# A change to a kernel

A Trainium2 kernel in raw Bass. Each change is traced through the code before it is run; then its result is given, and at the end why.

## The inputs

From the reference program:

~~~python
D_MODEL = 1024
BATCH = 1
SEQ = 1024
DEPTH = 1
RET_HEADS = 4
RET_DK = 64
RET_DV = 128
RET_QK = RET_HEADS * RET_DK
RET_V = RET_HEADS * RET_DV
CHUNK = 128
FOX_HEADS = 8
FOX_DH = 64
FOX_W = FOX_HEADS * FOX_DH
Q_BLOCK = 128
D_FF = -(-8 * D_MODEL // (3 * 256)) * 256
ROPE_BASE = 10000.0
EPS = 1e-6
IN_SIZES = (RET_QK, RET_QK, RET_V, RET_V, FOX_W, FOX_W, FOX_W, FOX_HEADS, D_MODEL, D_MODEL)
IN_COLS = sum(IN_SIZES)
ROPE_THETA = 10000.0
RMS_EPS = 1e-6
NEG_INF = -1e30
MLA_HEADS = 8
MLA_Q_RANK = 256
MLA_KV_RANK = 128
MLA_NOPE_DIM = 64
MLA_ROPE_DIM = 32
MLA_V_DIM = 64
MLA_QK_DIM = MLA_NOPE_DIM + MLA_ROPE_DIM
MLA_WIDTH = MLA_HEADS * MLA_V_DIM
DIL_CONFIGS = ((128, 1), (512, 4), (2048, 16))
DIL_GROUPS = len(DIL_CONFIGS)
DIL_HEADS_PER_GROUP = 8
DIL_HEAD_DIM = 64
DIL_HEADS = DIL_GROUPS * DIL_HEADS_PER_GROUP
DIL_QKV_WIDTH = DIL_HEADS * DIL_HEAD_DIM
DIL_WIDTH = DIL_HEADS_PER_GROUP * DIL_HEAD_DIM
IN_WIDTH = sum(IN_SPLITS)
def setup_inputs(seed=0):
    out = dict(first_inputs(seed))
    for name, value in second_inputs(seed + 1).items():
        if name != "x":
            out[name + "_2"] = value
    return out
def setup_inputs(seed=0):
    import zlib
    import numpy as np
    out = dict(_drawn_inputs(seed))
    spreads = {}
    factors = {'g_mix': 3.223,
     'g_ret_norm': 8.0,
     'g_fox_q': 8.0,
     'g_fox_k': 8.0,
     'g_ffn': 4.223,
     'attn_norm_g_2': 8.0,
     'b_gate_2': 22.437,
     'mla_q_norm_g_2': 8.0,
     'mla_kv_norm_g_2': 8.0,
     'final_norm_g_2': 2.669}
    for name, (base, spread) in spreads.items():
        noise = np.random.default_rng([zlib.crc32(name.encode()), seed]).standard_normal(out[name].shape)
        drawn = base * np.exp(spread * noise) if base else spread * noise
        out[name] = __import__('jax').numpy.asarray(drawn.astype(out[name].dtype))
    for name, factor in factors.items():
        out[name] = (out[name] * factor).astype(out[name].dtype)
    return out
~~~

## The kernel

This version passes the check below. Parts that the changes do not touch are left out, as marked.

~~~python
from contextlib import ExitStack
import numpy as np
import concourse.bass as bass
from concourse import mybir
F32 = mybir.dt.float32
F32R = mybir.dt.float32r
I32 = mybir.dt.int32
ACT = mybir.ActivationFunctionType
ALU = mybir.AluOpType
AX = mybir.AxisListType.X
P = 128
S = 1024
D = 1024
NT = S // P
KT = D // P
HALF = 512
D_FF = 2816
FT = D_FF // P
# ... lines 19 to 36 left out
        at, n = CONST[name]
# ... lines 38 to 68 left out
def weight_units(w):
    units = []
    def unit(*blocks):
        a = np.concatenate(blocks, 1)
        units.append(np.pad(a, ((0, 0), (0, HALF - a.shape[1]))))
# ... lines 74 to 90 left out
    def merge(parts, halves):
        def product(part, c):
            a, c0, n = part
            for k in range(0, n, 4):
                unit(*[rows(a, k + j, c0 + P * c, P) for j in range(4)])
        gate0, heads0, gate1, heads1 = parts
        for _ in range(halves):
            product(gate0, 0)
        product(gate1, 0)
        for c in range(KT):
            for part in ((gate0, gate1) if c + 1 < KT else ()):
# ... lines 102 to 119 stand in the diff
    uq, ukv = w["w_uq_2"][0], w["w_ukv_2"][0]
# ... lines 121 to 123 left out
    for what in AHEAD:
        if what == "qk":
            latent_head(0)
        elif what in ("v0", "v1"):
# ... lines 128 to 135 left out
    for h in range(8):
        blocks = [np.concatenate([rows(w2, k, C2[n] + 512 * g + 64 * h, 64) for n in ("q", "k")], 1)
                  for g in range(3) for k in range(KT)]
        blocks += [rows(w2, k, (C2["z_mla"] if h < 4 else C2["z_dil"]) + P * (h % 4), P) for k in range(KT)]
# ... lines 140 to 150 stand in the diff
        self.pos = {s: k + 1 for k, s in enumerate(steps)}
        assert len(self.pos) == self.per, "a step's name is not unique"
    def start(self, eng):
        if self.loops:
            eng.sem_inc(self.sem, self.per)
    def at(self, step, i=0):
        return i * self.per + (self.pos[step] + self.per if self.loops else self.pos[step])
    def did(self, ins, step):
        assert self.steps[self.n % self.per] == step, (step, self.steps[self.n % self.per])
        self.n += 1
        ins.then_inc(self.sem, 1)
    def wait(self, eng, step, i=0):
        eng.wait_ge(self.sem, self.at(step, i))
    def wait_before(self, eng, step, i=0):
        eng.wait_ge(self.sem, self.at(step, i) - self.per)
def flat(*parts):
    out = []
    for x in parts:
        out += [x] if isinstance(x, str) else list(x)
    return out
def build_two_blocks(nc, x, g_mix, b_forget, g_ret, g_fq, g_fk, g_ffn, pos, g_attn, b_gate,
                     g_mq, g_mkv, g_final, consts, stream, out, stop=None, dbg=None):
    root = ExitStack()
    with root:
        def sb(name, shape, dt=F32, scope=root):
            return scope.enter_context(nc.sbuf_tensor(name, shape, dt))
        def sem(name):
            return root.enter_context(nc.semaphore(name))
        def scratch(name, shape):
            return nc.dram_tensor(name, shape, F32, kind="Internal").ap()
        x_rows = x.rearrange("a (t p) d -> p (a t) d", p=P)
        out_rows = out.rearrange("a (t p) d -> p (a t) d", p=P)
        x1_dram = scratch("x1_dram", [P, NT, D])
# ... lines 184 to 189 stand in the diff
        wl = sb("wl", [P, 2, HALF], F32R)
        zeros = sb("zeros", [P, 1])
        hth = sb("hth", [P, KT, S], F32R)
        htl = sb("htl", [P, KT, S], F32R)
# ... lines 194 to 200 left out
        raw_in = [sem("raw_in0"), sem("raw_in1")]
        zero_set = sem("zero_set")
        w_hi, w_split, begun = sem("w_hi"), sem("w_split"), sem("units_begun")
# ... lines 204 to 221 left out
        def gemm_tokens(pe, units, n, u0, bank_free, line, steps, xh=hth, xl=htl, ready=None, tiles=range(NT), after=None, between=None):
            last = units[-1][-1]
# ... lines 224 to 258 left out
        def gemm_features(pe, blocks, u0, bank_free, line):
# ... lines 260 to 274 left out
        def feature_step(pe, u, k, bank, line, step, halves=(0, 1)):
# ... lines 276 to 278 left out
            for half in halves:
                for q, (w, a) in enumerate(((wh, hth), (wl, hth), (wh, htl))):
                    ins = nc.tensor.matmul(ps[:, bank + half, :], w[:, j, c:c + P], a[:, k, HALF * half:HALF * half + HALF],
                                           start=k == 0 and q == 0, stop=k == KT - 1 and q == 2)
                    if k % 4 == 0 and half == 0 and q == 0:
                        ins.then_inc(begun, 1)
            if k == KT - 1 and 1 in halves:
                line.did(ins, step)
        def feature_block(pe, u, bank, line, step, after=None):
            for k in range(KT):
                feature_step(pe, u, k, bank, line, step)
# ... lines 290 to 297 stand in the diff
                self.junk = sb(name + "_junk", [P, 2, HALF], F32, scope)
# ... lines 299 to 301 left out
                self.loaded, self.gain_in = [sem(f"{name}_loaded{t}") for t in range(NT if source is not None else 0)], sem(name + "_gain_in")
                ts = range(NT)
# ... lines 304 to 309 stand in the diff
                self.act_order = [("root", t) for t in ts] if final else [("root", 0), ("root", 1)] + (
                    [step for t in ts for step in (("root", t + 2), ("hi", t))][:-3] + [("hi", NT - 2), ("hi", NT - 1)] if whole else
                    [("root", 2), ("hi", 0), ("root", 3), ("hi", 1), ("hi", 2), ("hi", 3),
                     ("root", 4), ("root", 5), ("hi", 4), ("root", 6), ("hi", 5), ("root", 7), ("hi", 6), ("hi", 7)])
# ... lines 314 to 320 stand in the diff
                self.stored = sem(name + "_stored")
            def load_tile(self, act, t):
                act.dma_start(self.X[:, t, :], self.source[:, t, :]).then_inc(self.loaded[t], 16)
            def load(self, act):
                act.dma_start(self.G[:], self.gain.partition_broadcast(P)).then_inc(self.gain_in, 16)
            def tile_loaded(self, act, c, t):
                act.wait_ge(self.loaded[t], 16)
            def bank(self, t, h):
                return (2 * t + h) % 8 if self.source is not None else 4 * (t // 4) + (2 * t + h) % 4
# ... lines 330 to 350 left out
            def act(self, act, tile_ready, store=None):
                a, v, p = self.a, self.v, self.p
                whole = self.source is not None
                def root(t):
# ... lines 355 to 361 left out
                for what, t in self.act_order:
# ... lines 363 to 365 left out
                    for h in range(2):
                        p.wait(act, f"tr{t}.{h}")
# ... lines 368 to 373 stand in the diff
                for t in range(NT):
                    self.v.wait(sp, f"xn{t}")
                    sp.wait_ge(self.halved, t + 1)
                    sp.dma_start(out_rows[:, t, :], self.X[:, t, :]).then_inc(self.stored, 16)
                sp.wait_ge(self.stored, 16 * NT)
# ... lines 379 to 391 left out
            def scaled(self, dve, t):
# ... lines 393 to 402 left out
                cols = slice(HALF if self.final else 0, D)
                to = self.X[:, t, cols] if self.final else self.XN[:, t % 2, :]
# ... lines 405 to 411 stand in the diff
                        ps[:, self.bank(t, h), :].rearrange("p (k n) -> p k n", k=4),
                        hth[:, 4 * h:4 * h + 4, to], ALU.subtract), f"lo{t}.{h}")
            def dve(self, dve):
                for t in range(NT):
                    self.lows(dve, t)
                    self.scaled(dve, t + 2)
# ... lines 418 to 450 left out
            def transposes(self, pe, t, bank_free):
                self.v.wait(pe, f"xn{t}")
                for h in range(2):
                    if self.source is not None and t >= 4:
                        self.v.wait(pe, f"lo{t - 4}.{h}")
                    elif self.source is None and t % 4 >= 2:
                        self.v.wait(pe, f"lo{t - 2}.{h}")
                    else:
                        bank_free(self.bank(t, h))
                    for k in range(4):
                        ins = nc.tensor.transpose(ps[:, self.bank(t, h), P * k:P * k + P],
                                                  self.XN[:, t % 2, P * (4 * h + k):P * (4 * h + k) + P], ident[:])
                    self.p.did(ins, f"tr{t}.{h}")
            def pe(self, pe, bank_free):
                for t in range(NT):
                    self.transposes(pe, t, bank_free)
            def ready(self, pe, half):
                self.v.wait(pe, f"lo{4 * half + 3}.1")
        class Retention:
            LEAD = 2
            def __init__(self, scope):
                self.Z = sb("ret_z", [P, NT, HALF], F32, scope)
# ... lines 473 to 495 left out
                last = NT - 1
# ... lines 497 to 736 left out
            def __init__(self, kt, at, mask=None):
                self.kt, self.at, self.mask = kt, at, mask
        class Unit:
            def __init__(self, hh, q0, width, tiles, maxima):
                self.hh, self.q0, self.width, self.tiles, self.maxima = hh, q0, width, tiles, maxima
        class Streamed:
            HEADS, PROJ, MAX, OUT, LEAD, RING = 8, 2, 4, 6, 1, 2
# ... lines 744 to 936 left out
        class Fox(Streamed):
            MX_AT, ROW_AT, NEWTON = ((-7, -6, -5, -4), (-1, -1, -1, 0)), (-2, 4), 3
            V_BANKS = (0, 1, 6, 7)
            STEPS = (2, 0, 1, 2, 2, 2, 2, 1, 1, 1, 2)
# ... lines 941 to 972 left out
            def unit(self, qb):
                tiles = [KeyTile(k, max(0, P * (k - 4 * qb)), self.causal_t[:] if k >= 4 * qb else None) for k in range(4 * qb + 4)]
                return Unit(0, HALF * qb, HALF, tiles, [(P * (4 * qb + t + 1), causal_r[:]) for t in range(4)])
# ... lines 976 to 1211 left out
                self.a = Line(sem(name + "_act"), ["g0", "g1"])
# ... lines 1213 to 1257 left out
                def low(k):
                    dve.wait_ge(self.ch, k + 1)
                    nc.vector.tensor_tensor(htl[:, k, :], self.M[:, k, :], hth[:, k, :], ALU.subtract).then_inc(self.cl, 1)
# ... lines 1261 to 1319 left out
            def __init__(self, scope, merge):
                self.m = merge
                self.R = sb("heads_raw", [P, 8, S], F32, scope)
                self.inn = [sem(f"heads_in{k}") for k in range(8)]
                self.hi, self.lo = sem("heads_hi"), sem("heads_lo")
# ... lines 1325 to 1330 left out
            def dve(self, dve):
                for k in range(8):
                    dve.wait_ge(self.hi, k + 1)
                    nc.vector.tensor_tensor(self.m.OTl[:, k, :], self.R[:, k, :], self.m.OTh[:, k, :], ALU.subtract).then_inc(self.lo, 1)
                dve.wait_ge(self.lo, 8)
# ... lines 1336 to 1344 left out
            def load(self, act, k):
                q = k % 4
                act.dma_start(self.R[:, q, :], heads_dram[2 + k // 4][k % 4]).then_inc(self.inn[q], 16)
                act.dma_start(self.Z[:, q, :], sz_dram[k]).then_inc(self.inn[q], 16)
# ... lines 1349 to 1361 left out
                def product(k):
                    q = k % 4
                    dve.wait_ge(self.inn[q], 32 * (k // 4) + 32)
                    nc.vector.tensor_tensor(self.R[:, q, :], self.R[:, q, :], self.Z[:, q, :], ALU.mult).then_inc(self.gated, 1)
# ... lines 1366 to 1373 left out
        class OutProjection:
            TRANSPOSES = {4: 0, 6: 1}
            def __init__(self, name, norm, merge, source):
                self.norm, self.merge, self.source = norm, merge, source
                self.loaded, self.stored = sem(name + "_loaded"), sem(name + "_stored")
                self.v = Line(sem(name + "_dve"), [f"x{c}.{t}" for c in range(2) for t in range(NT)])
                self.p = Line(sem(name + "_pe"), [f"g{c}.{t}" for c in range(2) for t in range(NT)])
            def act(self, act):
                self.merge.py.wait(act, "y1", KT - 1)
                act.dma_start(self.norm.X[:], self.source).then_inc(self.loaded, 16)
            def summed(self, act, c, t):
                self.v.wait(act, f"x{c}.{t}")
            def store(self, act, t):
                act.dma_start(x1_dram[:, t, :], self.norm.X[:, t, :]).then_inc(self.stored, 16)
# ... lines 1388 to 1397 left out
            def merged_out(self, pe, t):
                m = self.merge
                line, step = ((m.a, "g0"), (m.v, "m0"), (m.a, "g1"), (m.v, "m1"))[t // 2]
# ... lines 1401 to 1403 left out
            def pe(self, pe, u0):
# ... lines 1405 to 1407 left out
                for c in range(2):
                    gemm_tokens(pe, [[(k, 0)] for k in range(KT)], HALF, u0 + 8 * c,
                                (lambda t: self.merged_out(pe, t)) if c == 0 else (lambda t: self.v.wait(pe, f"x0.{t}")),
# ... lines 1411 to 1444 stand in the diff
                        u = 4 * half + 2 * w + k // 4
                        if k % 4 == 0:
                            use_unit(pe, u0 + u)
                        for q, (m, a) in enumerate(((wh, hth), (wl, hth), (wh, htl))):
                            ins = nc.tensor.matmul(ps[:, bank + half, :], m[:, u % 2, P * (k % 4):P * (k % 4) + P],
                                                   a[:, k, HALF * half:HALF * half + HALF], start=k == 0 and q == 0, stop=k == KT - 1 and q == 2)
                            if k % 4 == 0 and q == 0:
                                ins.then_inc(begun, 1)
                        if between:
                            between(KT * w + k)
                    if half:
                        self.p.did(ins, which)
            def pe(self, pe, u0, bank_free):
# ... lines 1458 to 1498 stand in the diff
                    rounded(1, i)
                    norm.first_squares(act, self.summed, (2 * i - 4, 2 * i - 3))
                with act.Fori(6, FT // 2) as i:
                    rounded(1, i)
            def summed(self, act, c, t):
                act.wait_ge(self.added, NT * c + t + 1)
            def store(self, act, t):
                act.dma_start(x1_dram[:, t, :], self.X[:, t, :]).then_inc(self.stored, 16)
            def split(self, dve, c, i, s):
# ... lines 1508 to 1518 stand in the diff
                        self.split(dve, c, i, 1)
                    if c == 0:
                        dve.wait_ge(self.hi, FT + 1)
                        nc.vector.tensor_tensor(self.fl[:, 0, :], self.ff.FF[:, 0, :], self.fh[:, 0, :], ALU.subtract).then_inc(self.lo, 1)
# ... lines 1523 to 1535 left out
            def pe(self, pe, u0, norm):
# ... lines 1537 to 1539 left out
                def product(s, t, begins):
# ... lines 1541 to 1549 left out
                    if s == 1:
                        ins.then_inc(self.full, 1)
                def step(i, s, c, first=False, final=False):
                    u = u0 + FT * c + 2 * i + s
                    pe.wait_ge(self.lo, FT * c + 2 * i + s + 1)
                    use_unit(pe, u)
# ... lines 1556 to 1564 stand in the diff
                            if t == 0 and q == 0:
                                ins.then_inc(begun, 1)
                            if t == 0 and q == 1:
                                ins.then_inc(self.kdone, 1)
                        if final:
                            ins.then_inc(self.full, 1)
# ... lines 1571 to 1585 left out
        def rope(dve, line, i, prefix, x1, x2, cos, sin, t1, t2, loops=True):
# ... lines 1587 to 1745 left out
        class Latents(Streamed):
            LEAD, RING, PROJ = 2, 3, 3
# ... lines 1748 to 1780 left out
            def bank(self, h, what):
                return self.PROJ if h else {"q0": 4, "k0": 5, "q1": 6, "k1": 7}[what]
# ... lines 1783 to 1999 left out
            def __init__(self, g, tiles, c0, c1, mask):
                self.g, self.tiles, self.c0, self.c1, self.mask = g, tiles, c0, c1, mask
        class Dilated:
            HEADS, SLOTS, RING, LEAD = 8, 10, (2, 3, 0), 2
# ... lines 2004 to 2126 left out
            def bank(self, g):
                return 2 * (g % 2)
# ... lines 2129 to 2291 left out
                def low(s, g):
                    low_queries(s, g)
                    low_keys(s, g)
# ... lines 2295 to 2483 left out
                def sums(s):
                    v.wait(pe, f"cmb{s}")
                    for c in range(8):
                        ins = nc.tensor.transpose(ps[:, self.sums_bank(s), c:c + 1], self.OS[64:65, P * c:P * c + P], ident[64:65, 64:65])
                    p.did(ins, f"lt{s}")
# ... lines 2489 to 2533 left out
        def scoped(make):
            with ExitStack() as scope:
                return make(scope)
        norm1 = scoped(lambda s: NormStage("norm1", s, g_mix[0], source=x_rows))
        ret = scoped(Retention)
        fox = scoped(Fox)
        merge1 = scoped(lambda s: Merge("merge1", s, (0, 1), None))
# ... lines 2541 to 2551 stand in the diff
            lat = Latent(cts)
# ... lines 2553 to 2556 left out
        with ExitStack() as s:
            s.enter_context(nc.sbuf_tensor("merge2_inputs", [P, 8 * S * 2], F32))
            gate2 = GateHeads(s, merge2)
        norm4 = scoped(lambda s: NormStage("norm4", s, g_final, final=True))
        out1 = OutProjection("out1", norm2, merge1, x_rows)
        out2 = OutProjection("out2", norm4, merge2, x1_dram)
        u = {}
        at = 0
# ... lines 2565 to 2572 left out
        def _(sp):
            norm1.load_tile(sp, 1)
            sp.dma_start(ident[:], const("ident")).then_inc(ident_in, 16)
# ... lines 2576 to 2585 stand in the diff
            nc.gpsimd.memset(zeros[:], 0.0).then_inc(zero_set, 1)
            pool.wait_ge(zero_set, 1)
            pool.sem_inc(w_split, 2)
            with pool.Fori(0, N_UNITS // 2) as j:
                for s in range(2):
                    pool.wait_ge(raw_in[s], 16 * j + 16)
# ... lines 2592 to 2597 left out
        def _(act):
# ... lines 2599 to 2615 left out
            out1.act(act)
# ... lines 2617 to 2625 stand in the diff
            act.wait_ge(down.stored, 16 * NT)
# ... lines 2627 to 2629 left out
            act.wait_ge(ahead.stored, 32)
# ... lines 2631 to 2639 left out
        def _(dve):
# ... lines 2641 to 2652 left out
            split1.dve(dve)
# ... lines 2654 to 2660 stand in the diff
            mla.dve(dve)
# ... lines 2662 to 2670 left out
        def _(pe):
# ... lines 2672 to 2713 left out
~~~

## The check

Each version is built for the chip and then run in the instruction-level simulator with its race detector on. The run must end, and the outputs must be finite and agree with the reference within bounds. A version can fail by a data race, a semaphore race, a deadlock, NaN or inf, wrong values, a read of memory that it has not written, or a refusal by the build. The simulator fills memory that was never written with NaN and refuses most reads of bytes that still belong to an earlier tile. The race detector takes semaphore waits and drains, with what follows from them, as order. Queue order serves between TensorE's matmuls and transposes, except in the row-tile case below; on another engine it does not order a compute instruction's write after an earlier compute instruction's read, whatever the distance. It also counts as data races, when nothing orders them, two engines on one PSUM bank and 32-partition quadrant, reads included; two matmuls from different row tiles of one tiling mode into one bank and quadrant; and two Pool instructions in which different Q7 cores both read or both write the same 16 partitions, the cores being counted from each operand's start partition. A wait on an engine's compute instruction covers its earlier compute instructions. Most reads of SBUF or PSUM bytes last written under another tensor's name are refused, padding included.

## Change 1, to the kernel above

~~~diff
--- before.py
+++ after.py
@@ -102,18 +102,19 @@
                 product(part, c + 1)
             for part in (heads0, heads1):
                 product(part, c)
-    def plain(a, kts):
+    def plain(a, ks):
         for c in range(0, a.shape[1], HALF):
-            for k in range(kts):
+            for k in ks:
                 unit(rows(a, k, c, HALF))
     merge([(w1, C1["a_r"], 8), (w["w_ret_o"][0], 0, 4), (w1, C1["a_f"], 8), (w["w_fox_o"][0], 0, 4)], 1)
-    plain(w["w_out"][0], KT)
-    for c in range(FT):
+    plain(w["w_out"][0], range(KT))
+    def gate_and_up(c):
         blocks = [rows(w[n][0], k, P * c, P) for n in ("w_gate", "w_up") for k in range(KT)]
-        for half in range(2 if c == 0 else 1):
-            for b in range(0, 16, 4):
-                unit(*blocks[b:b + 4])
-    plain(w["w_down"][0], FT)
+        for b in range(0, 16, 4):
+            unit(*blocks[b:b + 4])
+    for c in (0, 0, 1):
+        gate_and_up(c)
+    plain(w["w_down"][0], FF_ORDER)
     for half in range(2):
         for k in range(KT):
             unit(rows(w2, k, C2["lat"], LAT))
@@ -140,11 +141,16 @@
         for b in range(0, len(blocks), 4):
             unit(*blocks[b:b + 4])
     merge([(w2, C2["g_mla"], 8), (w["w_o_mla_2"][0], 0, 4), (w2, C2["g_dil"], 8), (w["w_o_dil_2"][0], 0, 4)], 2)
-    plain(w["w_out_2"][0], KT)
+    plain(w["w_out_2"][0], range(KT))
+    for c in range(FT - PAIRED, FT):
+        gate_and_up(c)
     return np.stack(units)
+PAIRED = 20
+FF_ORDER = [FT - 2, FT - 1] + list(range(FT - 2))
 AHEAD = [0, 1, 2, 3, 4, 5, "v0", 6, 7, "v1", 8, 9, "qk", 10, 11, 12, 13, 14, 15]
-U_A, U_FOX, U_MERGE, U_OUT, U_UP, U_DOWN, U_LAT, U_MLA, U_DIL = 24, 28, 48, 16, 92, 44, 16, len(AHEAD) + 7, 80
+U_A, U_FOX, U_MERGE, U_OUT, U_UP, U_DOWN, U_LAT, U_MLA, U_DIL = 24, 28, 48, 16, 12, 44, 16, len(AHEAD) + 7, 80
 N_UNITS = U_A + U_FOX + 2 * U_MERGE + 2 + 2 * U_OUT + U_UP + U_DOWN + U_LAT + U_MLA + U_DIL
+N_ALL = N_UNITS + 4 * PAIRED
 class Line:
     def __init__(self, sem, steps, loops=False):
         self.sem, self.steps, self.per, self.loops, self.n = sem, steps, len(steps), loops, 0
@@ -184,6 +190,7 @@
         heads_dram = scratch("heads_dram", [4, 4, P, S])
         sz_dram = scratch("sz_dram", [8, P, S])
         vd_dram = scratch("vd_dram", [3, S, HALF])
+        ff_dram = scratch("ff_dram", [FT, P, S])
         ps = root.enter_context(nc.psum_tensor("ps", [P, 8, HALF], F32))
         raw = sb("raw", [P, 2, HALF])
         wh = sb("wh", [P, 2, HALF], F32R)
@@ -290,8 +297,8 @@
                 if after:
                     after(k)
         class NormStage:
-            def __init__(self, name, scope, gain, final=False, X=None, source=None):
-                self.gain, self.final, self.source = gain, final, source
+            def __init__(self, name, scope, gain, final=False, X=None, source=None, keeps=False):
+                self.gain, self.final, self.source, self.keeps = gain, final, source, keeps
                 self.X = sb(name + "_x", [P, NT, D], F32, scope) if X is None else X
                 self.G = sb(name + "_g", [P, D], F32, scope)
                 self.XN = sb(name + "_xn", [P, 2, D], F32, scope)
@@ -304,6 +311,7 @@
                 root = lambda t: [f"sq1.{t}", f"rt{t}"] if t < NT else []
                 scale = lambda t: [f"rec{t}", f"xn{t}"] if t < NT else []
                 two = lambda w, t: [f"{w}{t}.{h}" for h in range(2)]
+                highs = lambda t: flat(*[[f"hi{t}.{h}"] + [f"full{t}.{h}"] * (keeps and t >= 4) for h in range(2)])
                 whole = source is not None
                 first = ["warm"] if whole else [f"sq0.{t}" for t in ts] + ["warm"]
                 base = [] if whole else ["base"]
@@ -314,7 +322,7 @@
                 self.act_order = [step for step in self.act_order if step[1] < NT]
                 lows = (0, "s2", 1, "s3", 2, 3, "s4", "s5", 4, "s6", 5, "s7", 6, 7) if not whole else flat(*[[str(t), f"s{t + 2}"] for t in ts])
                 chain = [scale(int(x[1:])) if str(x)[0] == "s" else two("lo", int(x)) for x in lows]
-                self.a = Line(sem(name + "_act"), flat(first, *[root(t) if what == "root" else two("hi", t) for what, t in self.act_order]))
+                self.a = Line(sem(name + "_act"), flat(first, *[root(t) if what == "root" else highs(t) for what, t in self.act_order]))
                 self.v = Line(sem(name + "_dve"), flat(base, [f"xg{t}" for t in ts], *map(scale, ts)) if final else flat(base, scale(0), scale(1), *chain))
                 self.halved = sem(name + "_halved")
                 self.p = Line(sem(name + "_pe"), flat(*[two("tr", t) for t in ts]))
@@ -368,6 +376,10 @@
                         a.did(nc.scalar.activation(
                             hth[:, 4 * h:4 * h + 4, P * t:P * t + P],
                             ps[:, self.bank(t, h), :].rearrange("p (k n) -> p k n", k=4), ACT.Copy), f"hi{t}.{h}")
+                        if self.keeps and t >= 4:
+                            a.did(nc.scalar.activation(
+                                self.full[h][:, :, P * (t - 4):P * (t - 4) + P],
+                                ps[:, self.bank(t, h), :].rearrange("p (k n) -> p k n", k=4), ACT.Copy), f"full{t}.{h}")
                     if store:
                         store(act, t)
             def store_out(self, sp):
@@ -405,7 +417,7 @@
                 v.did(nc.vector.scalar_tensor_tensor(to, self.X[:, t, cols], self.r[:, 1, t:t + 1], self.G[:, cols], ALU.mult, ALU.mult), f"xn{t}")
             def lows(self, dve, t):
                 for h in range(2):
-                    self.a.wait(dve, f"hi{t}.{h}")
+                    self.a.wait(dve, f"full{t}.{h}" if self.keeps and t >= 4 else f"hi{t}.{h}")
                     to = slice(P * t, P * t + P)
                     self.v.did(nc.vector.tensor_tensor(
                         htl[:, 4 * h:4 * h + 4, to],
@@ -1411,34 +1423,223 @@
                                 self.p, [f"g{c}.{t}" for t in range(NT)], ready=lambda k: pe.wait_ge(self.merge.cl, k + 1),
                                 between=between if c else None)
         class FeedForward:
+            ORDER = ("g1a", "s2x2", "s1x1", "s3x3", "g2c", "s4d", "u2x4")
+            BANK = dict(g1a=0, s2x2=1, s1x1=2, s3x3=1, g2c=0, s4d=2, u2x4=1)
+            RAW = dict(g1a=0, g2c=1, u2x4=3)
+            SUM = dict(s1x1=0, s2x2=1, s3x3=2, s4d=3)
             def __init__(self, scope, norm):
                 self.norm = norm
                 self.FF = sb("ff", [P, FT, S], F32, scope)
+                self.a, self.v, self.p = (Line(sem("up_" + e), steps) for e, steps in (("act", self.act_steps()), ("dve", self.dve_steps()), ("pe", self.pe_steps())))
+                self.raw_in = [sem("up_raw_in0"), sem("up_raw_in1")]
+                self.staged_out = [sem("up_staged_out0"), sem("up_staged_out1")]
+                self.back = [sem(f"up_back{n}") for n in range(len(self.BACK))]
+            BACK = ((2, 8), (8, 12), (12, 15), (15, 18), (18, FT))
+            def place(self, scope):
+                self.W = sb("up_raw", [P, 2, 4, HALF], F32, scope)
+                self.sums = sb("up_sums", [P, 4, HALF], F32, scope)
+                self.Wh = sb("up_wh", [P, 7, HALF], F32R, scope)
+                self.Wl = sb("up_wl", [P, 7, HALF], F32R, scope)
+                self.Xh = {x: sb(f"up_{x}h", [P, 4, HALF], F32R, scope) for x in ("x1", "x2", "x3")}
+                with ExitStack() as over:
+                    self.fx1, self.fx2, self.fx3 = (sb("up_" + x, [P, 4, HALF], F32, over)[:] for x in ("x1", "x2", "x3"))
+                self.Xl = {x: sb(f"up_{x}l", [P, 4, HALF], F32R, scope) for x in ("x1", "x2", "x3")}
+                with ExitStack() as over:
+                    self.c1, self.u, self.up2, self.gate2, self.sg1, self.up1 = (
+                        sb("up_" + n, [P, HALF], F32, over) for n in ("c1", "u", "up2", "gate2", "sg1", "up1"))
                 with ExitStack() as over:
                     self.g = sb("ff_gate", [P, 2, HALF * 2], F32, over)
-                self.a = Line(sem("up_act"), ["s0", "s1"], loops=True)
-                self.v = Line(sem("up_dve"), ["m0", "m1"], loops=True)
-                self.p = Line(sem("up_pe"), ["g0", "u0", "g1", "u1"], loops=True)
-            def act(self, act):
-                self.a.start(act)
-                with act.Fori(0, FT // 2) as i:
-                    for j in range(2):
-                        self.p.wait(act, f"g{j}", i)
-                        self.v.wait_before(act, f"m{j}", i)
-                        self.a.did(nc.scalar.activation(self.g[:, j, :], ps[:, 4 * j:4 * j + 2, :].rearrange("p a b -> p (a b)"), ACT.Silu), f"s{j}")
-            def dve(self, dve, in_last):
-                def product(i, j, to):
-                    self.a.wait(dve, f"s{j}", i)
-                    self.p.wait(dve, f"u{j}", i)
-                    self.v.did(nc.vector.tensor_tensor(to, self.g[:, j, :], ps[:, 4 * j + 2:4 * j + 4, :].rearrange("p a b -> p (a b)"), ALU.mult), f"m{j}")
-                self.v.start(dve)
-                last = FT // 2 - 1
-                with dve.Fori(0, last) as i:
-                    for j in range(2):
-                        product(i, j, self.FF[:, bass.ds(2 * i + j, 1), :].rearrange("p a b -> p (a b)"))
-                product(last, 0, self.FF[:, 2 * last, :])
-                in_last(dve)
-                product(last, 1, self.FF[:, 2 * last + 1, :])
+                    self.fx4 = sb("up_x4", [P, 4, HALF], F32, over)
+                k1, k2, t1, t2 = slice(0, 4), slice(4, 8), slice(0, HALF), slice(HALF, S)
+                self.Xh |= dict(a=hth[:, k1, t1], b=hth[:, k1, t2], c=hth[:, k2, t1], d=hth[:, k2, t2], x4=hth[:, k1, t2])
+                self.Xl |= dict(a=htl[:, k1, t1], b=htl[:, k1, t2], c=htl[:, k2, t1], d=htl[:, k2, t2], x4=htl[:, k1, t2])
+                self.norm.full = (self.fx3, self.fx2)
+            def act_steps(self):
+                his = lambda i: [f"hi{k}.{i}" for k in self.ORDER] if i < PAIRED else [""] * 7
+                out = flat("xh1", "xh3", "xh2", "s0", his(0), "s1", "xh4")
+                for i in range(PAIRED):
+                    h = his(i + 1)
+                    out += flat(f"c1.{i}", h[0:4], f"sg1.{i}", h[4:6], f"sg2.{i}", h[6])
+                return [x for x in out if x]
+            def dve_steps(self):
+                los = lambda i: [f"lo{k}.{i}" for k in self.ORDER] if i < PAIRED else [""] * 7
+                sums = lambda i: [f"{x}.{i}" for x in ("s1", "s2", "s3", "s4")] if i < PAIRED else []
+                out = flat("x1a", "x1", "x3", "x2", "xl1", "xl3", "x4a", "x4", "xl2", "m0", sums(0), los(0), "m1", "xl4")
+                for i in range(PAIRED):
+                    l = los(i + 1)
+                    out += flat(sums(i + 1), l[0], f"u.{i}", l[1:3], f"w.{i}", f"up2.{i}", l[3:5], f"gate2.{i}", l[5],
+                                f"up1.{i}", f"ff1.{i}", f"ff2.{i}", l[6])
+                return [x for x in out if x]
+            def pe_steps(self):
+                return ["g0", "u0", "g1", "u1"] + [f"{k}.{i}" for i in range(PAIRED) for k in self.ORDER]
+            def made(self, i, k):
+                return ps[:, 3 * (i % 2) + self.BANK[k], :]
+            def source(self, i, k):
+                return self.W[:, i % 2, self.RAW[k], :] if k in self.RAW else self.sums[:, self.SUM[k], :]
+            def sp(self, sp, stored):
+                def load(i):
+                    at = N_UNITS + 4 * i
+                    sp.dma_start(self.W[:, i % 2], stream[at:at + 4].rearrange("a p n -> p a n")).then_inc(self.raw_in[i % 2], 16)
+                def store(c):
+                    sp.dma_start(ff_dram[c], self.FF[:, c % 2, :]).then_inc(self.staged_out[c % 2], 16)
+                sp.wait_ge(stored, 16 * NT)
+                load(0)
+                load(1)
+                for c in range(2):
+                    self.v.wait(sp, f"m{c}")
+                    store(c)
+                for i in range(PAIRED):
+                    if i + 2 < PAIRED:
+                        self.v.wait(sp, f"lo{self.ORDER[-1]}.{i}")
+                        load(i + 2)
+                    if i < PAIRED - 2:
+                        self.v.wait(sp, f"ff2.{i}")
+                        store(i + 2)
+                for slot in range(2):
+                    sp.wait_ge(self.staged_out[slot], 16 * (FT // 2 - 1))
+                for n, (a, b) in enumerate(self.BACK):
+                    if n == 0:
+                        self.v.wait(sp, f"lo{self.ORDER[-1]}.{PAIRED - 1}")
+                    if n == 1:
+                        self.p.wait(sp, f"{self.ORDER[-1]}.{PAIRED - 1}")
+                    sp.dma_start(self.FF[:, a:b, :], ff_dram[a - 2:b - 2].rearrange("a p n -> p a n")).then_inc(self.back[n], 16)
+            def act(self, act, first_round):
+                a, v, p = self.a, self.v, self.p
+                copy = lambda out, x: nc.scalar.activation(out, x, ACT.Copy)
+                silu = lambda out, x: nc.scalar.activation(out, x, ACT.Silu)
+                def high(i, k):
+                    if k in self.RAW:
+                        act.wait_ge(self.raw_in[i % 2], 16 * (i // 2 + 1))
+                    else:
+                        v.wait(act, f"{k[0:2]}.{i}")
+                    a.did(copy(self.Wh[:, self.ORDER.index(k), :], self.source(i, k)), f"hi{k}.{i}")
+                v.wait(act, "x1")
+                a.did(copy(self.Xh["x1"][:], self.fx1), "xh1")
+                v.wait(act, "x3")
+                a.did(copy(self.Xh["x3"][:], self.fx3), "xh3")
+                v.wait(act, "x2")
+                a.did(copy(self.Xh["x2"][:], self.fx2), "xh2")
+                p.wait(act, "g0")
+                a.did(silu(self.g[:, 0, :], ps[:, 0:2, :].rearrange("p a b -> p (a b)")), "s0")
+                for k in self.ORDER:
+                    high(0, k)
+                p.wait(act, "g1")
+                a.did(silu(self.g[:, 1, :], ps[:, 4:6, :].rearrange("p a b -> p (a b)")), "s1")
+                v.wait(act, "x4")
+                p.wait(act, "u1")
+                a.did(copy(self.Xh["x4"], self.fx4[:]), "xh4")
+                for i in range(PAIRED):
+                    def after(k):
+                        p.wait(act, f"{k}.{i}")
+                    def next_high(k):
+                        if i + 1 < PAIRED:
+                            high(i + 1, k)
+                    after("g1a")
+                    if i:
+                        v.wait(act, f"up1.{i - 1}")
+                    else:
+                        v.wait(act, "m1")
+                    a.did(copy(self.c1[:], self.made(i, "g1a")), f"c1.{i}")
+                    next_high("g1a")
+                    for k in ("s2x2", "s1x1", "s3x3"):
+                        after(k)
+                        next_high(k)
+                    after("g2c")
+                    v.wait(act, f"ff1.{i - 1}" if i else "xl4")
+                    a.did(silu(self.sg1[:], self.made(i, "g2c")), f"sg1.{i}")
+                    next_high("g2c")
+                    after("s4d")
+                    next_high("s4d")
+                    if i == PAIRED - 1:
+                        first_round(act)
+                    v.wait(act, f"gate2.{i}")
+                    a.did(silu(self.gate2[:], self.gate2[:]), f"sg2.{i}")
+                    after("u2x4")
+                    next_high("u2x4")
+            def dve(self, dve, first_low):
+                a, v, p = self.a, self.v, self.p
+                tt = nc.vector.tensor_tensor
+                Xh, Xl = self.Xh, self.Xl
+                def low(i, k):
+                    n = self.ORDER.index(k)
+                    a.wait(dve, f"hi{k}.{i}")
+                    v.did(tt(self.Wl[:, n, :], self.source(i, k), self.Wh[:, n, :], ALU.subtract), f"lo{k}.{i}")
+                def sums(i):
+                    dve.wait_ge(self.raw_in[i % 2], 16 * (i // 2 + 1))
+                    g1, g2, u1, u2 = (self.W[:, i % 2, n, :] for n in range(4))
+                    s1, s2, s3, s4 = (self.sums[:, n, :] for n in range(4))
+                    v.did(tt(s1, u1, u2, ALU.add), f"s1.{i}")
+                    v.wait(dve, f"s1.{i}")
+                    v.did(tt(s2, s1, g1, ALU.subtract), f"s2.{i}")
+                    v.did(tt(s3, g1, u1, ALU.subtract), f"s3.{i}")
+                    v.wait(dve, f"s2.{i}")
+                    v.did(tt(s4, g2, s2, ALU.subtract), f"s4.{i}")
+                def product(j):
+                    a.wait(dve, f"s{j}")
+                    p.wait(dve, f"u{j}")
+                    v.did(tt(self.FF[:, j, :], self.g[:, j, :], ps[:, 4 * j + 2:4 * j + 4, :].rearrange("p a b -> p (a b)"), ALU.mult), f"m{j}")
+                v.did(tt(self.fx1, self.fx3, Xh["a"], ALU.subtract), "x1a")
+                v.wait(dve, "x1a")
+                v.did(tt(self.fx1, self.fx1, Xl["a"], ALU.subtract), "x1")
+                v.did(tt(self.fx3, self.fx2, self.fx3, ALU.subtract), "x3")
+                v.wait(dve, "x3")
+                v.did(tt(self.fx2, self.fx2, self.fx1, ALU.subtract), "x2")
+                for n, x in ((1, self.fx1), (3, self.fx3)):
+                    a.wait(dve, f"xh{n}")
+                    if n == 1:
+                        v.wait(dve, "x2")
+                    v.did(tt(Xl[f"x{n}"][:], x, Xh[f"x{n}"][:], ALU.subtract), f"xl{n}")
+                a.wait(dve, "xh2")
+                v.did(tt(self.fx4[:], Xh["c"], self.fx2, ALU.subtract), "x4a")
+                v.wait(dve, "x4a")
+                v.did(tt(self.fx4[:], self.fx4[:], Xl["c"], ALU.add), "x4")
+                v.did(tt(Xl["x2"][:], self.fx2, Xh["x2"][:], ALU.subtract), "xl2")
+                product(0)
+                sums(0)
+                for k in self.ORDER:
+                    low(0, k)
+                product(1)
+                a.wait(dve, "xh4")
+                v.did(tt(Xl["x4"], self.fx4[:], Xh["x4"], ALU.subtract), "xl4")
+                for i in range(PAIRED):
+                    def after(k):
+                        p.wait(dve, f"{k}.{i}")
+                    def next_low(k):
+                        if i + 1 < PAIRED:
+                            low(i + 1, k)
+                    staging = self.FF[:, i % 2, :]
+                    if i + 1 < PAIRED:
+                        v.wait(dve, f"los4d.{i}")
+                        sums(i + 1)
+                    next_low("g1a")
+                    if i:
+                        v.wait(dve, f"ff2.{i - 1}")
+                    a.wait(dve, f"c1.{i}")
+                    after("s2x2")
+                    v.did(tt(self.u[:], self.made(i, "s2x2"), self.c1[:], ALU.add), f"u.{i}")
+                    next_low("s2x2")
+                    next_low("s1x1")
+                    after("s3x3")
+                    v.did(tt(self.up2[:], self.made(i, "s3x3"), self.c1[:], ALU.add), f"w.{i}")
+                    v.wait(dve, f"w.{i}")
+                    v.did(tt(self.up2[:], self.made(i, "s1x1"), self.up2[:], ALU.add), f"up2.{i}")
+                    next_low("s3x3")
+                    next_low("g2c")
+                    after("s4d")
+                    v.wait(dve, f"u.{i}")
+                    v.did(tt(self.gate2[:], self.made(i, "s4d"), self.u[:], ALU.add), f"gate2.{i}")
+                    next_low("s4d")
+                    if i == PAIRED - 1:
+                        first_low(dve)
+                    after("u2x4")
+                    v.did(tt(self.up1[:], self.made(i, "u2x4"), self.c1[:], ALU.add), f"up1.{i}")
+                    a.wait(dve, f"sg1.{i}")
+                    v.wait(dve, f"up1.{i}")
+                    dve.wait_ge(self.staged_out[i % 2], 16 * (i // 2 + 1))
+                    v.did(tt(staging[:, 0:HALF], self.sg1[:], self.up1[:], ALU.mult), f"ff1.{i}")
+                    a.wait(dve, f"sg2.{i}")
+                    v.did(tt(staging[:, HALF:S], self.gate2[:], self.up2[:], ALU.mult), f"ff2.{i}")
+                    next_low("u2x4")
             def first_block(self, pe, u0, half, between=None):
                 for w, (which, bank) in enumerate((("g0", 0), ("u0", 2))):
                     for k in range(KT):
@@ -1458,41 +1659,68 @@
                 def between(n):
                     if n in (3, 6, 10, 12):
                         self.norm.transposes(pe, 4 + (3, 6, 10, 12).index(n), bank_free)
-                self.p.start(pe)
+                a, v, p = self.a, self.v, self.p
                 self.norm.ready(pe, 0)
                 self.first_block(pe, u0, 0, between)
                 self.norm.ready(pe, 1)
                 self.first_block(pe, u0, 1)
-                blocks = []
-                for j in range(2):
-                    for which, bank in (("g", 4 * j), ("u", 4 * j + 2)):
-                        blocks += [(hth, htl, k, bank, k == 0, f"{which}{j}" if k == 7 else None) for k in range(KT)]
-                gemm_features(pe, blocks[2 * KT:], u0 + 8, lambda bank: None, self.p)
-                with pe.Fori(1, FT // 2) as i:
-                    free = {0: lambda: self.a.wait_before(pe, "s0", i), 2: lambda: self.v.wait_before(pe, "m0", i),
-                            4: lambda: self.a.wait_before(pe, "s1", i), 6: lambda: self.v.wait_before(pe, "m1", i)}
-                    gemm_features(pe, blocks, u0 + 4 + 8 * i, lambda bank: free[bank](), self.p)
+                gemm_features(pe, [(hth, htl, k, bank, k == 0, step if k == 7 else None) for step, bank in (("g1", 4), ("u1", 6)) for k in range(KT)],
+                              u0 + 8, lambda bank: None, p)
+                for i in range(PAIRED):
+                    for n, k in enumerate(self.ORDER):
+                        v.wait(pe, f"lo{k}.{i}")
+                        if i == 0 and k in ("s2x2", "s1x1", "s3x3", "u2x4"):
+                            v.wait(pe, "xl" + k[3])
+                        if k == "g1a":
+                            if i < 2:
+                                v.wait(pe, f"m{i}")
+                            else:
+                                a.wait(pe, f"sg1.{i - 2}")
+                        elif k == "s2x2" and i >= 2:
+                            v.wait(pe, f"up1.{i - 2}")
+                        elif k == "s1x1" and i >= 2:
+                            v.wait(pe, f"gate2.{i - 2}")
+                        elif k == "s3x3":
+                            v.wait(pe, f"u.{i}")
+                        elif k == "g2c":
+                            a.wait(pe, f"c1.{i}")
+                        elif k == "s4d":
+                            v.wait(pe, f"up2.{i}")
+                        elif k == "u2x4":
+                            v.wait(pe, f"w.{i}")
+                        x = k[2:]
+                        begins, ends = k in ("g1a", "s2x2", "s1x1"), k not in ("g1a", "s2x2", "s1x1")
+                        for kt in range(4):
+                            for q, (w, m) in enumerate(((self.Wh, self.Xh), (self.Wl, self.Xh), (self.Wh, self.Xl))):
+                                ins = nc.tensor.matmul(self.made(i, k), w[:, n, P * kt:P * kt + P], m[x][:, kt, :],
+                                                       start=begins and kt == 0 and q == 0, stop=kt == 3 and q == 2, skip_group_check=not begins)
+                        p.did(ins, f"{k}.{i}")
         class Down:
             def __init__(self, scope, ff, x_dram):
                 self.ff, self.x_dram = ff, x_dram
-                self.fh, self.fl = hth, htl
+                self.fh, self.fl = hth[:, 4:6, :], htl[:, 4:6, :]
                 self.X = sb("down_x", [P, NT, D], F32, scope)
                 self.hi, self.lo, self.kdone = sem("down_hi"), sem("down_lo"), sem("down_kdone")
                 self.full, self.added = sem("down_full"), sem("down_added")
                 self.loaded, self.stored = sem("down_loaded"), sem("down_stored")
-            def act(self, act, u0, norm):
-                act.wait_ge(begun, u0 + 1)
-                for s in range(2):
-                    nc.scalar.activation(self.fh[:, s, :], self.ff.FF[:, s, :], ACT.Copy).then_inc(self.hi, 1)
-                self.ff.v.wait(act, "m1", FT // 2 - 1)
+            def first_round(self, act):
+                self.ff.v.wait(act, f"ff2.{PAIRED - 2}")
+                nc.scalar.activation(self.fh[:, 0, :], self.ff.FF[:, 0, :], ACT.Copy).then_inc(self.hi, 1)
+            def act(self, act, norm):
+                self.ff.v.wait(act, f"ff2.{PAIRED - 1}")
+                nc.scalar.activation(self.fh[:, 1, :], self.ff.FF[:, 1, :], ACT.Copy).then_inc(self.hi, 1)
                 act.dma_start(self.X[:], self.x_dram).then_inc(self.loaded, 16)
                 def rounded(c, i):
                     for s in range(2):
                         act.wait_ge(self.kdone, FT * c + 2 * i + s + 1)
                         nc.scalar.activation(self.fh[:, s, :], self.ff.FF[:, bass.ds(2 * i + s, 1), :].rearrange("p a b -> p (a b)"),
                                              ACT.Copy).then_inc(self.hi, 1)
-                with act.Fori(1, FT // 2) as i:
-                    rounded(0, i)
+                for n in range(2, FT):
+                    for m, (at, _) in enumerate(self.ff.BACK):
+                        if n == at:
+                            act.wait_ge(self.ff.back[m], 16)
+                    act.wait_ge(self.kdone, n + 1)
+                    nc.scalar.activation(self.fh[:, n % 2, :], self.ff.FF[:, n, :], ACT.Copy).then_inc(self.hi, 1)
                 with act.Fori(0, 2) as i:
                     rounded(1, i)
                 for i in range(2, 6):
@@ -1508,11 +1736,11 @@
                 dve.wait_ge(self.hi, FT * c + 2 * i + s + 1)
                 nc.vector.tensor_tensor(self.fl[:, s, :], self.ff.FF[:, bass.ds(2 * i + s, 1), :].rearrange("p a b -> p (a b)"),
                                         self.fh[:, s, :], ALU.subtract).then_inc(self.lo, 1)
-            def first_splits(self, dve):
-                for s in range(2):
-                    dve.wait_ge(self.hi, s + 1)
-                    nc.vector.tensor_tensor(self.fl[:, s, :], self.ff.FF[:, s, :], self.fh[:, s, :], ALU.subtract).then_inc(self.lo, 1)
+            def first_low(self, dve, s=0):
+                dve.wait_ge(self.hi, s + 1)
+                nc.vector.tensor_tensor(self.fl[:, s, :], self.ff.FF[:, s, :], self.fh[:, s, :], ALU.subtract).then_inc(self.lo, 1)
             def dve(self, dve, norm):
+                self.first_low(dve, 1)
                 for c in range(2):
                     with dve.Fori(1, FT // 2) as i:
                         self.split(dve, c, i, 0)
@@ -1556,9 +1784,9 @@
                     for t in range(NT):
                         if first and c:
                             pe.wait_ge(self.added, t + 1)
-                        elif first:
-                            line, last = ((self.ff.a, "s0"), (self.ff.v, "m0"), (self.ff.a, "s1"), (self.ff.v, "m1"))[t // 2]
-                            line.wait(pe, last, FT // 2 - 1)
+                        elif first and t < 6:
+                            line, last = ((self.ff.a, "sg1"), (self.ff.v, "up1"), (self.ff.v, "gate2"))[t % 3]
+                            line.wait(pe, f"{last}.{PAIRED - 2 + t // 3}")
                         for q, (a, b) in enumerate(((self.fh, wh), (self.fh, wl), (self.fl, wh))):
                             ins = nc.tensor.matmul(ps[:, t, :], a[:, s, P * t:P * t + P], b[:, s, :],
                                                    start=first and q == 0, stop=final and q == 2)
@@ -2541,11 +2769,14 @@
         with ExitStack() as s:
             s.enter_context(nc.sbuf_tensor("merge1_inputs", [P, 8 * S * 2], F32))
             split1 = SplitHeads(s, merge1)
-        norm2 = scoped(lambda s: NormStage("norm2", s, g_ffn[0]))
+        norm2 = scoped(lambda s: NormStage("norm2", s, g_ffn[0], keeps=True))
         ffs = ExitStack()
         with ffs:
             ff = FeedForward(ffs, norm2)
             down = Down(ffs, ff, x1_dram)
+        with ExitStack() as s:
+            s.enter_context(nc.sbuf_tensor("ff_staging", [P, 2, S], F32))
+            ff.place(s)
         norm3 = scoped(lambda s: NormStage("norm3", s, g_attn[0], X=down.X))
         cts = ExitStack()
         with cts:
@@ -2576,10 +2807,13 @@
             for t in range(2, NT):
                 norm1.load_tile(sp, t)
             sp.dma_start(small[:, 0:436], consts[:, 128:128 + 436]).then_inc(const_in, 16)
-            with sp.Fori(0, N_UNITS // 2) as j:
-                for s in range(2):
-                    sp.wait_ge(w_split, 2 * j + s + 1)
-                    sp.dma_start(raw[:, s, :], stream[bass.ds(2 * j + s, 1)].rearrange("a p n -> (a p) n")).then_inc(raw_in[s], 16)
+            for a, b in ((0, u["down"]), (u["down"], N_UNITS)):
+                with sp.Fori(a // 2, b // 2) as j:
+                    for s in range(2):
+                        sp.wait_ge(w_split, 2 * j + s + 1)
+                        sp.dma_start(raw[:, s, :], stream[bass.ds(2 * j + s, 1)].rearrange("a p n -> (a p) n")).then_inc(raw_in[s], 16)
+                if a == 0:
+                    ff.sp(sp, out1.stored)
             norm4.store_out(sp)
         @block.gpsimd
         def _(pool):
@@ -2617,9 +2851,9 @@
             norm2.load(act)
             norm2.first_squares(act, out1.summed, range(NT))
             norm2.act(act, out1.summed, out1.store)
-            ff.act(act)
             act.wait_ge(out1.stored, 16 * NT)
-            down.act(act, u["down"], norm3)
+            ff.act(act, down.first_round)
+            down.act(act, norm3)
             norm3.load(act)
             norm3.act(act, down.summed, down.store)
             lat.act(act)
@@ -2654,7 +2888,7 @@
             merge1.dve(dve)
             out1.dve(dve)
             dve.wait_ge(out1.stored, 16 * NT)
-            ff.dve(dve, down.first_splits)
+            ff.dve(dve, down.first_low)
             down.dve(dve, norm3)
             dve.wait_ge(down.stored, 16 * NT)
             lat.dve(dve, mla.stage_angles, mla.stage_keys)
~~~

### Trace

1. The hunks in order.
 - `weight_units`: `plain` takes a k list. Gate/up units are emitted for c = 0, 0, 1, then 20 blocks at the end. `U_UP` goes 92→12, and `FF_ORDER` and `PAIRED` are new.
 - `ff_dram` [22, P, S] is new.
 - `NormStage` gains `keeps`: extra `full{t}.{h}` copies for t ≥ 4, and `lows` waits on them.
 - `FeedForward`: a seven-product scheme with new SBUF tensors, PSUM banks 0-5, nine new semaphores, and SP loads and stores.
 - `Down`: `fh`/`fl` become k rows 4:6, with new first rounds, `back` waits and bank waits.
 - Driver: `ff.place` at an 8 KiB offset, the SP loop cut at `u["down"]`, and `out1.stored` waited before `ff.act`.

2. Unit counts. Merge emits 16·2 gate and 16 head units = 48. The units before down are 24+28+48+16+12 = 128, which is even, so `Fori(0, 64)` then `Fori(64, ...)` lose no unit. `N_UNITS` drops by 80 and stays even. Paired block i reads `stream[N_UNITS+4i : +4]` as gate k0-3, gate k4-7, up k0-3, up k4-7. `RAW` 0, 1, 3 and `g1, g2, u1, u2` match that. The declared shape of `stream` stands in left-out lines.

3. Algebra. x1 = b−a, x3 = d−b, x2 = d−x1, x4 = c−x2; s1 = u1+u2, s2 = s1−g1, s3 = g1−u1, s4 = g2−s2.
 - Bank 0: g1a, then +g2c, which is gate for t1.
 - Bank 1: s2x2, then +s3x3, then +u2x4. Adding c1 after each gives u, w and up1.
 - Bank 2: s1x1. Adding w gives up2; then +s4d with u gives gate2.
 - Expanding up1: P1+P6+P7+u2(c−x2) = u1a+u2c. The remaining outputs follow the same identity. `full = (fx3, fx2)` supplies b (h=0) and d (h=1) for tokens 512-1023.

4. Do unstarted products accumulate properly? `start=begins and ...` clears a bank only at g1a, s2x2 and s1x1. The Trainium skill says a matmul without the first flag adds where the bit is set, and that `last_mm` changes nothing. Each continuation covers the same 512 columns and 128 partitions, and no other start hits that bank between. `skip_group_check` is passed for these.

5. Space and aliases, in KiB from the scope's base: staging 0-8, W 8-24, sums 24-32, Wh 32-46, Wl 46-60, Xh 60-84, fx1-3 and Xl 84-108, c1/u/up2/gate2 108-116 under g, sg1/up1 116-120 under fx4 116-124. FF is 0-88 and down.X 88-120. The end grows by about 4. Visible fixed tensors are about 76 more; the full sum needs left-out lines.

6. Do W, sums and Wh overwrite live norm2 data? X lies at 0-32, then G and XN. SP waits `stored >= 128`. The store of tile 7 is issued after ACT waited `tr7`, which follows `xn7` and the root steps. ACT and DVE also wait on `stored`. Closed.

7. The x chain on DVE. `v.wait(dve, "x1a")` stands before x1 and before x3 overwrites fx3. `x3` is waited before x2 overwrites fx2. xl1 in place waits `xh1` and `x2`. xl2 in place follows `v.wait x4a`, the other reader of fx2, and `xh2`. xh4 overwrites hth rows 0:4, tokens t2, after `p.wait(act, "u1")`, and xl4 follows xh4. Each `full` copy precedes its `lo` by `self.a.wait(dve, f"full...")`, so later bank reuse through `lo` covers that extra PSUM read too.

8. g against the small temporaries. c1.0 waits `m1`. u.0 and w.0 wait `c1.0`, so both products have read g. sg1.0 waits `xl4`. up1.0 waits u2x4.0, which waited `"xl" + k[3]` = `xl4`. fx4 is free by then.

9. Round 0, by line order. PE g1a waits lo and m0. ACT makes c1, then hi g1a.1. DVE, after lo s4d.0, makes sums(1), lo g1a.1, then u.0. PE s3x3 waits u.0; w and up2 follow; s4d waits up2; gate2 follows; u2x4 waits w; then up1, ff1, and sg2→ff2. ACT issues hi k.1 only after product k.0, so no cycle is left. `dve_steps` and `act_steps` match the calls, the l[1:3], l[3:5], h[0:4] and h[4:6] groups included.

10. Middle round i=7, banks 3-5. g1a waits sg1.5, s2x2 waits up1.5, s1x1 waits gate2.5: the last readers of banks 3, 4, 5. Within the round g2c waits c1, s3x3 waits u, u2x4 waits w, s4d waits up2. ACT reads only bank 3, DVE banks 4 and 5. Banks for i=1 overlap s1's 4-5, and `m1` implies `s1`. No bank conflict.

11. Same-engine overwrites, since a DVE queue does not order a write after a read. `v.wait ff2.{i-1}` precedes u.i, covering u, up2, gate2 and up1. c1.i waits up1.{i-1}; sg1.i waits ff1.{i-1}. sums(i+1) waits `los4d.i`, the last lo reading sums, and each lo waited its hi. Wh[n] is rewritten after product k.i, which waited lo k.i, and Wl follows through hi. All close.

12. SP counters. W: load(i+2) waits `lou2x4.i`, the last reader; raw_in reaches 16(i//2+1). Staging: the slot 0 stores are c = 0, 2, ..., 18, ten of them, 160. ff1.18 waits 16·10 = 160, ff1.0 waits 16, ff1.2 waits 32. Each store on a slot is issued only after the earlier one was waited on through ff1. The final wait 16·10 matches.

13. Read-back. FF[n] = block n−2 for n ≥ 2, and slots 0, 1 hold blocks 20, 21: exactly `FF_ORDER`. Rows 2-7 (8-32) cover W and sums, after the last lo. Rows 8-21 (32-88) cover Wh, Wl, Xh and part of x1l, after `u2x4.19`. ACT waits `back` at n = 2, 8, 12, 15, 18.

14. Does SP, absent from the unit loop, deadlock PE? Loading unit 127 needs unit 125 split, which depends only on the plain gate/up blocks. Paired products use no shared unit. Down's units come after the read-back, and nothing in `ff.sp` waits on Down. Closed.

15. Down's start. `fh` row 4 is written after ACT's `after("s4d")` in round 19. g2c and s4d, the users of rows 4:8, are done, and u2x4 reads rows 0:4. fl row 4 follows DVE's wait on s4d, and row 5 comes later. X's load waits ff2.19, which follows up1.19 and thus all PE products. Bank waits t = 0..5 give sg1/up1/gate2 of 18, then 19: banks 0-5. The kdone target n+1 equals the old `2*i+s+1`; its initial count is in left-out lines, unchanged by the diff.

16. Weighing. No fault is found. The riskiest access is ACT's write of `self.fh[:, 0, :]` over hth row 4 while round 19 is unfinished, closed by `after("s4d")` and u2x4's use of rows 0:4 only. Remaining risk is the unseen SBUF total and the stream declaration. The forecast is a pass.

Verdict before the run: it passes the check (chance of passing: 85 in 100).

### Result

The version passed the check. It also gave the right result on a Trainium2 chip.

## Why change 1 passed

A near version failed with a data race:

~~~text
PsumBankConflict: PSUM bank conflict (core 0): DVE READ(ps) and the earlier Activation READ(ps) both use PSUM bank 4, partitions 0-31, and nothing orders them: the earlier instruction is Activation instruction #514 and engine DVE is only synchronized with Activation instructions through #513.
Prior Instruction I-1334 : ACT Activation out=[dt.float32@up_x3_set:[[2048, 128], [512, 4], [1, 128]]] in=[dt.float32@ps_set+2048:[[4096, 128], [1, 512]], 0, 1, 0] func=ActivationFunctionType.Copy  update:S[norm2_act]++1
[cut]
~~~

From that version to this one:

~~~diff
--- before.py
+++ after.py
@@ -418,5 +418,5 @@
             def lows(self, dve, t):
                 for h in range(2):
-                    self.a.wait(dve, f"hi{t}.{h}")
+                    self.a.wait(dve, f"full{t}.{h}" if self.keeps and t >= 4 else f"hi{t}.{h}")
                     to = slice(P * t, P * t + P)
                     self.v.did(nc.vector.tensor_tensor(
@@ -468,6 +468,4 @@
                     elif self.source is None and t % 4 >= 2:
                         self.v.wait(pe, f"lo{t - 2}.{h}")
-                        if self.keeps and t >= 6:
-                            self.a.wait(pe, f"full{t - 2}.{h}")
                     else:
                         bank_free(self.bank(t, h))
@@ -481,6 +479,4 @@
             def ready(self, pe, half):
                 self.v.wait(pe, f"lo{4 * half + 3}.1")
-                if self.keeps and half:
-                    self.a.wait(pe, "full7.1")
         class Retention:
             LEAD = 2
@@ -1583,10 +1579,9 @@
                     p.wait(dve, f"u{j}")
                     v.did(tt(self.FF[:, j, :], self.g[:, j, :], ps[:, 4 * j + 2:4 * j + 4, :].rearrange("p a b -> p (a b)"), ALU.mult), f"m{j}")
-                self.norm.a.wait(dve, "full7.1")
                 v.did(tt(self.fx1, self.fx3, Xh["a"], ALU.subtract), "x1a")
                 v.wait(dve, "x1a")
                 v.did(tt(self.fx1, self.fx1, Xl["a"], ALU.subtract), "x1")
                 v.did(tt(self.fx3, self.fx2, self.fx3, ALU.subtract), "x3")
-                v.wait(dve, "x1")
+                v.wait(dve, "x3")
                 v.did(tt(self.fx2, self.fx2, self.fx1, ALU.subtract), "x2")
                 for n, x in ((1, self.fx1), (3, self.fx3)):
@@ -1615,6 +1610,9 @@
                     staging = self.FF[:, i % 2, :]
                     if i + 1 < PAIRED:
+                        v.wait(dve, f"los4d.{i}")
                         sums(i + 1)
                     next_low("g1a")
+                    if i:
+                        v.wait(dve, f"ff2.{i - 1}")
                     a.wait(dve, f"c1.{i}")
                     after("s2x2")
~~~

The change adds a second ScalarE reader of each norm2 transpose bank: for t ≥ 4, `full{t}.{h}` copies `ps[:, self.bank(t, h), :]` right after `hi{t}.{h}`, and VectorE's `lows` then reads the same bank. What keeps them apart is `self.a.wait(dve, f"full{t}.{h}" if self.keeps and t >= 4 else f"hi{t}.{h}")`.

The near version waited only for `hi`. Its message names a `Copy` into `up_x3` from `ps_set+2048`, which is 4·512 and so bank 4: `full4.0`, Activation #514. VectorE was synchronized through #513, likely `hi4.0`; its own read is likely that of `lo4.0`.

The rule comes from the message, and the Trainium skill's PSUM page agrees: two engines on one bank and quadrant collide, reads against reads included, and on trn2 such readers can get wrong data. No chip run of the near version is shown (not run).

The passing wait also carries the orders whose explicit waits were dropped. `transposes` waits `lo{t - 2}`, `ready` waits `lo7.1`, and VectorE has passed `full7.1` before `x1a`; each now implies the matching `full` copy.

The trace in hindsight. The forecast was right. Step 7 reached the deciding line: each `full` copy comes before its `lo` through the changed wait, so PE's bank reuse through `lo` is covered too. It gave this one sentence, mainly about later bank reuse, and never stated the ScalarE and VectorE read-read conflict; step 16 ranked the `fh` write over hth row 4 as riskiest instead. Steps 2, 5 and 15 rested partly on left-out lines: the `stream` shape, the SBUF total and the initial `kdone` count. The build and the matching outputs settle those three doubts.

To carry over. When a second engine instruction is added that reads a PSUM bank, check that the next engine to touch that bank waits for the last of those reads and not the first, even if all of them only read.
